# A change to a kernel

A Trainium2 kernel in Tile. Each change is traced through the code before it is run; then its result is given, and at the end why.

## The inputs

From the reference program:

~~~python
D_MODEL = 1024
BATCH = 1
SEQ = 1024
DEPTH = 2
HEAD_DIM = 64
SB_HEADS = 4
MLA_HEADS = 6
MLA_Q_RANK = 256
MLA_KV_RANK = 128
MLA_NOPE = 64
MLA_ROPE = 32
MLA_V = 64
MLA_QK = MLA_NOPE + MLA_ROPE
ROPE_THETA = 10000.0
SW_HEADS = 6
SW_KV_HEADS = 2
WINDOW = 128
REL_BUCKETS = 32
REL_MAX_DIST = 128
BLOCK = 128
D_FF = 2816
CONV_W = 3
EPS = 1e-6
NEG = -1e30
D_MIX = SB_HEADS * HEAD_DIM + MLA_HEADS * MLA_V + SW_HEADS * HEAD_DIM
IN_SPLITS = (SB_HEADS * HEAD_DIM, SB_HEADS * HEAD_DIM, SB_HEADS * HEAD_DIM,
             MLA_Q_RANK, MLA_KV_RANK, MLA_ROPE,
             SW_HEADS * HEAD_DIM, SW_KV_HEADS * HEAD_DIM, SW_KV_HEADS * HEAD_DIM)
D_IN = 3 * SB_HEADS * HEAD_DIM + MLA_Q_RANK + MLA_KV_RANK + MLA_ROPE + (SW_HEADS + 2 * SW_KV_HEADS) * HEAD_DIM
kernel_name = 'hybrid_sb_mla_swa_convffn_block'
~~~

The reference program's inputs, by name, type and shape:

~~~text
x: float32 [1, 1024, 1024]
c: float32 [1, 1024]
positions: int32 [1, 1024]
rel_table: float32 [32, 6]
norm1_g: float32 [2, 1024]
norm2_g: float32 [2, 1024]
w_ada: float32 [2, 1024, 6144]
b_ada: float32 [2, 6144]
w_in: float32 [2, 1024, 1824]
mla_cq_g: float32 [2, 256]
w_uq: float32 [2, 256, 576]
mla_ckv_g: float32 [2, 128]
w_ukv: float32 [2, 128, 768]
mla_qn_g: float32 [2, 96]
mla_kn_g: float32 [2, 96]
sw_qn_g: float32 [2, 64]
sw_kn_g: float32 [2, 64]
sw_sinks: float32 [2, 6]
w_out: float32 [2, 1024, 1024]
w_up: float32 [2, 1024, 5632]
conv_w: float32 [2, 3, 5632]
conv_b: float32 [2, 5632]
w_down: float32 [2, 2816, 1024]
~~~

## The kernel

This version passes the check below. Parts that the changes do not touch are left out, as marked.

~~~python
import math
from contextlib import ExitStack
import numpy as np
import concourse.bass as bass
import concourse.tile as tile
from concourse import bass_utils, mybir
from concourse.masks import make_identity
from concourse._compat import with_exitstack
F32 = mybir.dt.float32
F32R = mybir.dt.float32r
BF16 = mybir.dt.bfloat16
I32 = mybir.dt.int32
# ... lines 13 to 17 left out
P = 128
S = 1024
D = 1024
NB = S // P
KB = D // P
DEPTH = 2
NF = 22
# ... lines 25 to 27 left out
G2 = 11
W5 = 4
WHL = 8
WRAW = 3
HP = 60
LA_M = 3
LA_SB = 1
LA_SW = 2
KA = 4
KN = 1
C_N1, C_N2, C_BADA, C_CW, C_CB = 0, 8, 16, 64, 196
C_CQG, C_CKVG, C_QN, C_KN, C_SQ, C_SK = 240, 242, 243, 244, 245, 246
# ... lines 40 to 43 left out
def hybrid_trunk(ctx, tc, x, cT, pos, rel, w_ada, w_sbqk, w_g3, w_g1, w_g2, w_uq, w_ukv,
# ... lines 45 to 47 left out
    const = ctx.enter_context(tc.tile_pool(name="const", bufs=1))
    sml = ctx.enter_context(tc.tile_pool(name="sml", bufs=2))
    big = ctx.enter_context(tc.tile_pool(name="big", bufs=G4))
    wp = ctx.enter_context(tc.tile_pool(name="wp", bufs=WHL))
# ... lines 52 to 54 left out
    def g4(shape, dt=F32, name="g"):
        return big.tile(shape, dt, tag="g4", name=name)
    def g2(shape, dt=F32, name="h"):
        return big.tile(shape, dt, tag="g2", bufs=G2, name=name)
    def w5(shape, dt=F32, name="w"):
        return big.tile(shape, dt, tag="w5", bufs=W5, name=name)
    def psA(name="pa"):
        return ps.tile([P, S], F32, tag="A", bufs=1, name=name)
    def psB(name="pb"):
        return ps.tile([P, 512], F32, tag="B", bufs=3, name=name)
    def psD(name="pd"):
        return ps.tile([P, 512], F32, tag="D", bufs=3, name=name)
    def mm(o, lh, rh, start, stop):
        pe.matmul(o, lh, rh, start=start, stop=stop)
    def mm3(o, lh, rh, first, last):
        mm(o, lh[0], rh[0], first, False)
        mm(o, lh[0], rh[1], False, False)
        mm(o, lh[1], rh[0], False, last)
    def f(ap):
        return ap.bitcast(F32)
    ident = const.tile([P, P], F32, name="ident")
# ... lines 76 to 84 left out
    for n, (step, base, cm) in enumerate(((-1, -1, 1), (-1, 0, 1), (1, 0, -1))):
# ... lines 86 to 116 left out
    ang = g2([P, NB, 16], name="ang")
    kk = g2([P, NB, 16], name="kk")
# ... lines 119 to 125 left out
    for dst, shift in ((sinT, 0.0), (cosT, 0.25)):
# ... lines 127 to 135 left out
        last_silu.append(act.activation(dst[:], dst[:], AF.Sin))
# ... lines 137 to 139 left out
    x0 = dtile([KB, P, S], F32, "x0")
    x1 = [dtile([KB, P, 512], F32, f"x1_{X}") for X in range(2)]
    LX = [(l, X) for l in range(DEPTH) for X in range(2)]
# ... lines 143 to 149 left out
    d_mix = {(l, X, fb): dtile([P, 2, 512], F32R, f"dmix{l}{X}{fb}") for l, X in LX for fb in range(KB)}
    def dma(o, i):
        o, i = (t.bitcast(F32) if t.dtype == F32R else t for t in (o, i))
        nc.sync.dma_start(o, i)
# ... lines 154 to 161 left out
    def after(ins, prev):
        for p in prev:
            tc.add_manual_dep(ins.ins, p.ins.name, mybir.DependencyInfo(
                mybir.DependencyClass.NoSync, mybir.DependencyReason.DATA), reason="act table order")
    def split_raw(raw, shape, name, lo_eng=None, new=None, prev=()):
        new = new or (lambda n: wp.tile(shape, F32R, tag="whl", name=n))
        hi, lo = new(f"{name}_h"), new(f"{name}_l")
        after(act.copy(hi[:], raw[:]), prev)
        (lo_eng or pool).tensor_tensor(lo[:], raw[:], f(hi[:]), op=ALU.subtract)
        return hi, lo
    def split_w(dram_ap, shape, name, lo_eng=None, new=None):
        raw = wp.tile(shape, F32, tag="wraw", bufs=WRAW, name=f"{name}_r")
        dma(raw[:], dram_ap)
        return split_raw(raw, shape, name, lo_eng, new)
    def junk():
        return sml.tile([P, 256], BF16, tag="junk", bufs=1, name="junk")
    def step(cost, fn, *args):
        return (cost, lambda: fn(*args))
    def run(steps):
        for _, fn in steps:
            fn()
    def merge(main, fill):
        tm, tf = sum(c for c, _ in main), sum(c for c, _ in fill)
        out, i, am, af = [], 0, 0.0, 0.0
        for s in main:
            out.append(s)
            am += s[0]
            while i < len(fill) and af * tm <= tf * am:
                af += fill[i][0]
# ... lines 191 to 215 stand in the diff
            dve.scalar_tensor_tensor(acc[:], raw[:], sil[:, k:k + 1], acc[:],
                                     op0=ALU.mult, op1=ALU.add)
        if k == KB - 1:
            for hf in range(2):
                q = psB(f"adat{l}_{g}_{hf}")
                for j in range(4):
                    jj = hf * 4 + j
                    pe.transpose(q[:, j * P:(j + 1) * P], acc[:, jj * P:(jj + 1) * P], ident[:])
                c0 = g * 8 + hf * 4
                m = mods[l][:, c0:c0 + 4]
                dve.tensor_reduce(m, q[:].rearrange("p (a b) -> p a b", b=P), axis=AX.X, op=ALU.add)
                dve.tensor_tensor(m, m, colt[l][:, C_BADA + c0:C_BADA + c0 + 4], op=ALU.add)
                if g in (1, 4):
                    o = (0 if g == 1 else 8) + hf * 4
                    gcol = (C_N1 if g == 1 else C_N2) + hf * 4
                    dve.scalar_tensor_tensor(amod[l][:, o:o + 4], m, 1.0, colt[l][:, gcol:gcol + 4],
                                             op0=ALU.add, op1=ALU.mult)
    def ada_steps(l, gs):
        return [(0.1, lambda g=g, k=k: ada_step(l, g, k)) for g in gs for k in range(KB)]
# ... lines 235 to 237 left out
    def norm_steps(l, which, X):
        st = {}
        def sums():
            acc = g2([P, 512], name=f"nacc{l}{which}{X}")
            act.activation(acc[:], xsl(X, 0), AF.Square)
            for k in range(1, KB):
                sq = g2([P, 512], name=f"nsq{k}")
                act.activation(sq[:], xsl(X, k), AF.Square)
                dve.tensor_tensor(acc[:], acc[:], sq[:], op=ALU.add)
            q = psB(f"nms{l}{which}{X}")
            for b in range(4):
                mm(q[:, b:b + 1], acc[:, b * P:(b + 1) * P], ones[:, 0:1], True, True)
            v = sml.tile([P, 4], F32, tag="nv", name="nv")
            dve.tensor_scalar(v[:], q[:, 0:4], 1.0 / D, EPS, op0=ALU.mult, op1=ALU.add)
            rsqrt(v[:], 4)
            t = g2([P, 4, P], name="nt")
            dve.tensor_tensor(t[:], ident[:].unsqueeze(1).to_broadcast([P, 4, P]),
                              v[:].unsqueeze(2).to_broadcast([P, 4, P]), op=ALU.mult)
            r = st["r"] = psB(f"nr{l}{which}{X}")
            mm(r[:], ones[:], t[:].rearrange("p a b -> p (a b)"), True, True)
            hs[l, which, X] = ([], [])
        def pair(kp):
            hi = g4([P, 2, 512], F32R, name=f"hh{X}_{kp}")
            lo = g4([P, 2, 512], F32R, name=f"hl{X}_{kp}")
            for j in range(2):
                k = kp * 2 + j
                o = (0 if which == 1 else 8) + k
                a = amod[l][:, o:o + 1]
                o = (0 if which == 1 else 24) + k
                b = mods[l][:, o:o + 1]
                xr = g2([P, 512], name="nxr")
                dve.tensor_tensor(xr[:], xsl(X, k), st["r"][:], op=ALU.mult)
                act.activation(hi[:, j, :], xr[:], AF.Identity, scale=a, bias=b)
                if j:
                    act.activation(xr[:], xr[:], AF.Identity, scale=a, bias=b)
                else:
                    dve.tensor_scalar(xr[:], xr[:], a, b, op0=ALU.mult, op1=ALU.add)
                (dve if j else pool).tensor_tensor(lo[:, j, :], xr[:], f(hi[:, j, :]), op=ALU.subtract)
            hs[l, which, X][0].append(hi)
            hs[l, which, X][1].append(lo)
        return [(1.0, sums)] + [step(0.0, pair, kp) for kp in range(4)]
    def hslice(h, k, c0=0, n=512):
        return (h[0][k // 2][:, k % 2, c0:c0 + n], h[1][k // 2][:, k % 2, c0:c0 + n])
    def combine(o, n, targets, name):
# ... lines 282 to 284 left out
        act.copy(tmp[row0:row0 + 64, :n], o[oth:oth + 64, :n])
        for (_, ap, c, cn) in targets:
            dve.tensor_tensor(ap, o[row0:row0 + 64, c:c + cn], tmp[row0:row0 + 64, c:c + cn], op=ALU.add)
    def mix_out(l, X, fb, src):
        t = g4([P, 2, 512], F32R, name=f"mixo{fb}")
# ... lines 290 to 293 left out
    def proj(l, X):
        col, row = colt[l], rowt[l]
        st = {}
# ... lines 297 to 332 left out
        def sb_block(m):
            wh, wl = split_w(w_sbqk[l, m], [P, KB, P], f"wsb{m}", lo_eng=dve if m % 2 else pool)
# ... lines 335 to 421 left out
        def lat_w(g):
# ... lines 423 to 429 left out
        def up_proj(g, b):
            if b == 0:
                st["ssm", g] = sml.tile([P, 4, 6], F32, tag="ssm", name="ssm")
                st["q", g] = w5([P, 4, 3, 96], name=f"q{g}")
                st["k", g] = w5([P, 4, 3, 98], name=f"k{g}")
                pool.memset(st["k", g][:, :, :, 96:98], 1.0)
            if b % 2 == 0:
                st["v", g] = g4([P, 2, 3, P], F32R, name=f"v{g}_{b}")
            ssm = st["ssm", g]
            bs = slice(b * P, (b + 1) * P)
            la = [st["lat", fb] for fb in range(3)]
            q = psB(f"mq{b}_{g}")
            for k in range(2):
                mm3(q[:, :288], (la[k][:, 0, bs], la[k][:, 1, bs]), st["wq", g][k], k == 0, k == 1)
            q3 = q[:, :288].rearrange("p (h d) -> p h d", d=96)
            qd = st["q", g][:, b]
            act.copy(qd, q3)
# ... lines 447 to 449 left out
            kv = psB(f"mkv{b}_{g}")
            mm3(kv[:, :384], (la[2][:, 0, bs], la[2][:, 1, bs]), st["wkv", g], True, True)
            kv3 = kv[:, :384].rearrange("p (h d) -> p h d", d=P)
            kd = st["k", g][:, b, :, 0:64]
            act.copy(kd, kv3[:, :, 0:64])
# ... lines 455 to 458 left out
            act.copy(vd[:, :, 0:64], kv3[:, :, 64:128])
            dve.tensor_tensor(vd[:, :, 64:128], kv3[:, :, 64:128], f(vd[:, :, 0:64]), op=ALU.subtract)
            if b % 2:
                dma(d_mv[l, X, g][:, b - 1:b + 1], st["v", g][:])
        def qk_apply(g):
# ... lines 464 to 469 left out
            ts = slice(X * 4, X * 4 + 4)
# ... lines 471 to 485 left out
        def ml_operand(hd, qk):
            g, r = hd // 3, hd % 3
            src, gcol, nr, dst = ((st["q", g], C_QN, 96, d_mq), (st["k", g], C_KN, 97, d_mk))[qk]
            t = g4([97, 2, 512], F32R, name=f"mop{hd}")
            q = psB(f"mt{hd}_{qk}")
            for b in range(4):
                pe.transpose(q[0:nr, b * P:(b + 1) * P], src[:, b, r, 0:nr], ident[:])
            act.activation(t[0:nr, 0, :], q[0:nr, :], AF.Copy, scale=col[0:nr, gcol:gcol + 1])
            dve.scalar_tensor_tensor(t[0:96, 1, :], q[0:96, :], col[0:96, gcol:gcol + 1], f(t[0:96, 0, :]),
                                     op0=ALU.mult, op1=ALU.subtract)
            d = dst[l, X, hd]
            dma(d[0, 0:nr, :], t[0:nr, 0, :])
            dma(d[1, 0:96, :], t[0:96, 1, :])
        c1, c2, c3, cs = 4.2, 5.1, 3.9, 5.1
        G1 = [step(c1, tm_block, "wg1", w_g1, 416, b, ev1) for b in range(4)]
        G2 = [step(c2, tm_block, "wg2", w_g2, 512, b, ev2) for b in range(4)]
        SB = [step(cs, sb_block, m) for m in range(4)]
        G3 = [step(c3, tm_block, "wg3", w_g3, 384, b, ev3) for b in range(4)]
        lat = [step(0, lat_rstd), step(0, rope_key), step(0, lat_w, 0)]
        lat += [step(0, lat_scale, b) for b in range(4)]
        lat += [step(0.7, lat_transpose, fb) for fb in range(3)]
        ups = [[step(1.3, up_proj, g, b) for b in range(4)] + [step(0, qk_apply, g)] for g in range(2)]
        ops = [[step(0.8, ml_operand, 3 * g + r, qk) for r in range(3) for qk in range(2)] for g in range(2)]
        sw = [step(0, sw_rstd)] + [step(0.7, sw_operand, r) for r in range(4)]
        return G1, G2, SB + G3, sw, lat + ups[0] + [step(0, lat_w, 1)], ops[0] + ups[1] + ops[1]
    def mixers(l, X):
        col, row = colt[l], rowt[l]
        LK = 512 * (X + 1)
        keyt = g4 if X else g2
        mix = {}
        sw = {}
        def sw_load(g):
            q = sw["q", g] = []
            for r in range(3):
                t = g2([P, 512], F32R, name=f"swq{r}{g}")
                dma(t[:], d_sw[l, X, r][g])
                q.append(t)
            k2 = sw["k", g] = g4([P, 640], F32R, name=f"swk{g}")
            kl = sw["kl", g] = g4([64, 640], F32R, name=f"swkl{g}")
            v = sw["v", g] = g4([P, 5, P], F32R, name=f"swv{g}")
            src = [(1, X, slice(P, 640), slice(0, 512))]
            if X:
                src.append((0, 0, slice(0, P), slice(384, 512)))
            for n, Y, ds, ss in src:
                for p in range(2):
                    dma(k2[p * 64:p * 64 + 64, ds], d_sw[l, Y, 3][g, 0:64, ss])
                dma(kl[0:64, ds], d_sw[l, Y, 3][g, 64:128, ss])
                dma(v[:, 1:5] if n else v[:, 0:1], (d_vsw[l, Y][:] if n else d_vsw[l, Y][:, 3:4])[:, :, g, :])
            t = sw["b", g] = g4([P, 3, 256], name=f"bias{g}")
            for r in range(3):
                base = tz[g * 3 + r]
                dma(t[:, r, :], bass.AP(base.tensor, base.offset + 127, [[383, P], [1, 256]]))
            if g == 0:
                for r in range(3):
                    mix[5 + r] = g2([P, 512], name=f"mix{5 + r}")
                ns = sw["ns"] = sml.tile([P, 6], F32, tag="nsink", name="nsink")
                dve.tensor_scalar(ns[:], row[:, R_SINK:R_SINK + 6], -1.0, None, op0=ALU.mult)
        def sw_front(n, g):
            head = X == 0 and n == 0
            k0 = P if head else n * P
            W, bo = (P, P) if head else (256, 0)
            st = psA(f"sw{n}_{g}")
            s = sw["s", n, g] = g4([P, 3, 256], name=f"sws{n}_{g}")
            s3 = st[:, :768].rearrange("p (r k) -> p r k", k=256)
            ks = slice(k0, k0 + 256)
            for r in range(3):
                q_ = sw["q", g][r][:, n * P:(n + 1) * P]
                mm(s3[:, r, :], q_, sw["k", g][:, ks], r != 1, False)
                mm(s3[:, r, :], q_[0:64], sw["kl", g][0:64, ks], False, r != 0)
# ... lines 555 to 558 left out
            with tc.high_priority(HP):
                dve.tensor_tensor(s[:, :, :W], s3[:, :, :W], sw["b", g][:, :, bo:bo + W], op=ALU.add)
                dve.tensor_reduce(m[:], s[:, :, :W], axis=AX.X, op=ALU.max, negate=True)
                dve.tensor_tensor(m[:], m[:], sw["ns"][:, 3 * g:3 * g + 3], op=ALU.min)
                for r in range(3):
                    act.activation(s[:, r, :W], s[:, r, :W], AF.Exp, bias=m[:, r:r + 1],
                                   accum_out=sm[:, r:r + 1])
            dve.tensor_tensor(e[:], sk, m[:], op=ALU.add)
            act.activation(e[:], e[:], AF.Exp)
# ... lines 568 to 596 stand in the diff
            q2 = g2([P, 512], F32R, name=f"sbq{hd}")
            k2 = keyt([P, LK], F32R, name=f"sbk{hd}")
            kl = keyt([64, LK], F32R, name=f"sbkl{hd}")
            v = keyt([P, 4 * (X + 1), P], F32R, name=f"sbv{hd}")
            dma(q2[:], d_sb[l, X, m][r])
            for Y in range(X + 1):
                ys = slice(Y * 512, Y * 512 + 512)
                src = d_sb[l, Y, 2 + m]
                for p in range(2):
                    dma(k2[p * 64:p * 64 + 64, ys], src[r, 0:64])
                dma(kl[:, ys], src[r, 64:128])
                dma(v[:, Y * 4:Y * 4 + 4], d_vsb[l, Y][:, :, hd, :])
            sbo[hd] = (q2, k2, kl, v)
        def sb_front(hd, u):
            q2, k2, kl, _ = sbo[hd]
            pr = []
            for i in (2 * u, 2 * u + 1):
                L = (i + 1) * P
                qs = slice((i - 4 * X) * P, (i - 4 * X) * P + P)
                st = psA(f"sb{hd}_{i}")
                for c in range(0, L, 512):
# ... lines 618 to 620 left out
                    mm(st[:, c:c + nn], q2[:, qs], k2[:, c:c + nn], True, False)
                    mm(st[:, c:c + nn], q2[0:64, qs], kl[:, c:c + nn], False, not diag)
                    if diag:
                        mm(st[:, L - P:L], identb[:], mask_strict[:], False, True)
                w = keyt([P, LK], name=f"sbw{hd}_{i}")
                a = keyt([P, LK], name=f"sba{hd}_{i}")
                with tc.high_priority(HP):
                    act.activation(a[:, :L], st[:, :L], AF.Sigmoid, scale=-1.0)
                    act.activation(w[:, :L], st[:, :L], AF.Sigmoid)
                dve.tensor_tensor_scan(a[:, 0:L][:, ::-1], a[:, 0:L][:, ::-1],
                                       one1[:].to_broadcast([P, L]), 1.0, op0=ALU.mult, op1=ALU.mult)
# ... lines 632 to 668 stand in the diff
            c = (u - 2 * X) * 256
            combine(o, 256, [(r0, mix[fb][r0:r0 + 64, c:c + 256], 0, 256)], name)
# ... lines 671 to 685 stand in the diff
            q = g4([97, 2, 512], F32R, name=f"mlq{hd}")
            kh = keyt([97, LK], F32R, name=f"mlkh{hd}")
            kl = keyt([96, LK], F32R, name=f"mlkl{hd}")
            v = w5([P, 9, P], F32R, name=f"mlv{hd}")
            pool.memset(f(v[:, 8, :]), 1.0)
            dma(q[0:96], d_mq[l, X, hd][:, 0:96, :].rearrange("a p n -> p a n"))
            for Y in range(X + 1):
                ys = slice(Y * 512, Y * 512 + 512)
                dma(kh[:, ys], d_mk[l, Y, hd][0])
                dma(kl[:, ys], d_mk[l, Y, hd][1, 0:96])
                dma(v[:, Y * 4:Y * 4 + 4], d_mv[l, Y, g][:, :, r, :])
            mlo[hd] = (q, kh, kl, v)
        def row_max(hd, i):
# ... lines 699 to 702 left out
            for c in range(0, L, 512):
                sp = psB(f"mm{hd}_{i}")
# ... lines 705 to 707 left out
                mm(sp[:, 0:nn], q[0:96, 0, i * P:(i + 1) * P], kh[0:96, c:c + nn], True, not diag)
                if diag:
                    mm(sp[:, n - P:n], identb[:], mask_causal[:], False, True)
                with tc.high_priority(HP):
                    dve.tensor_reduce(mxs[hd][:, c // 512, i:i + 1], sp[:, :n], axis=AX.X, op=ALU.max)
        def max_row(hd):
            mx = mxs[hd]
            if X:
                dve.tensor_tensor(mx[:, 0], mx[:, 0], mx[:, 1], op=ALU.max)
            q = psB(f"mr{hd}")
            for i in range(4):
# ... lines 719 to 725 stand in the diff
            i0 = max(j - 4 * X, 0)
            c0 = min(i0 * P, 256)
            sp = psB(f"ms{hd}_{j}")
            ks = slice(j * P, (j + 1) * P)
            diag = j >= 4 * X
            mm(sp[:, c0:], kh[:, ks], q[:, 0, c0:], True, False)
            mm(sp[:, c0:], kh[0:96, ks], q[0:96, 1, c0:], False, False)
            mm(sp[:, c0:], kl[:, ks], q[0:96, 0, c0:], False, not diag)
            if diag:
                mm(sp[:, i0 * P:i0 * P + P], identb[:], mask_causalT[:], False, True)
            v0 = i0 * P
            pf = sml.tile([P, 512], F32, tag="pf", bufs=2, name="pf")
            pt = mpt[hd, j] = g4([P, 2, 512], F32R, name="mpt")
            with tc.high_priority(HP):
                act.activation(pf[:, v0:], sp[:, v0:], AF.Exp)
            if j % 2:
                act.copy(pt[:, 0, v0:], pf[:, v0:])
                dve.tensor_tensor(pt[:, 1, v0:], pf[:, v0:], f(pt[:, 0, v0:]), op=ALU.subtract)
            else:
                dve.tensor_copy(pt[:, 0, v0:], pf[:, v0:])
                pool.tensor_tensor(pt[:, 1, v0:], pf[:, v0:], f(pt[:, 0, v0:]), op=ALU.subtract)
        def pv_back(hd, j):
# ... lines 748 to 750 left out
            pt = mpt.pop((hd, j))
            v = mlo[hd][3]
            vv = bass.AP(v.tensor, v.offset + j * P, [list(v.ap[0]), [(8 - j) * P, 2], [1, P]])
            for i in range(max(j - 4 * X, 0), 4):
                for part in range(2):
                    mm(o[:, i * 256:(i + 1) * 256], pt[:, part, i * P:(i + 1) * P], vv,
                       j == 0 and part == 0 and i % 2 == 0,
                       j == 4 * X + i and part == 1 and i % 2 == 1)
        def pv_out(hd):
            if hd % 2 == 0:
                mixtm[hd // 2] = g2([P, 4, P], name=f"mixtm{hd}")
            mt = mixtm[hd // 2]
            o4 = mo.pop(hd)[:].rearrange("p (a b) -> p a b", b=256)
            rs = sml.tile([P, 4], F32, tag="rs4", bufs=2, name="rs4")
            dve.reciprocal(rs[:], o4[:, :, 128])
            tmp = sml.tile([P, 4, 64], F32, tag="otmp", name="otm")
            act.copy(tmp[:], o4[:, :, 64:128])
            dve.tensor_tensor(tmp[:], o4[:, :, 0:64], tmp[:], op=ALU.add)
            dve.tensor_tensor(mt[:, :, (hd % 2) * 64:(hd % 2) * 64 + 64], tmp[:],
                              rs[:].unsqueeze(2).to_broadcast([P, 4, 64]), op=ALU.mult)
            if hd % 2:
                fb = 2 + hd // 2
                q = psB(f"mxt{fb}")
                for j in range(4):
                    pe.transpose(q[:, j * P:(j + 1) * P], mt[:, j, :], ident[:])
# ... lines 776 to 803 stand in the diff
        def load():
            xt[X] = []
            for kp in range(4):
                t = g4([P, 2, 512], name=f"x_{l}_{X}_{kp}")
                src = x0[2 * kp:2 * kp + 2, :, X * 512:X * 512 + 512] if l == 0 else x1[X][2 * kp:2 * kp + 2]
                dma(t[:], src.rearrange("k p n -> p k n"))
                xt[X].append(t)
        def weights(m):
            if m < KB:
# ... lines 813 to 819 stand in the diff
            weights(m + 1)
            wh, wl = st["w"].pop(m)
            q = psD(f"wo{m}")
            for n, k in enumerate(order):
                t = st["mix"][k]
                mm3(q[:], (wh[:, k, :], wl[:, k, :]), (t[:, 0, :], t[:, 1, :]), n == 0, n == KB - 1)
            dve.scalar_tensor_tensor(xsl(X, m), q[:], gate1[:, m:m + 1], xsl(X, m), op0=ALU.mult, op1=ALU.add)
        return [step(0, load), step(0, weights, 0)], [step(0, load_mix)] + [step(5.1, block, m) for m in range(KB)]
    def ffn(l):
        col = colt[l]
        gate2 = mods[l][:, 40:48]
        ups_all, done, wts = [], [], {}
        def up_w(n):
            if n < len(ups_all):
                (fi, X), gv = ups_all[n]
                key = fi, gv, n if n and ups_all[n - 1] != ((fi, 1 - X), gv) else n - 1
                if key not in wts:
                    wts[key] = split_w(w_up[l, gv * NF + fi], [P, KB, P], f"wu{fi}_{gv}")
                return wts[key]
        def up(n, cv):
            wh, wl = up_w(n)
            up_w(n + 1)
            e, gv = ups_all[n]
            fi, X = e
            mb = gv * NF + fi
            h = hs[l, 2, X]
            q = psD(f"up{fi}_{gv}")
            for k in range(KB):
                mm3(q[:], (wh[:, k, :], wl[:, k, :]), hslice(h, k), k == 0, k == KB - 1)
            c = cv[e, gv] = g2([P, 512], name=f"cv{fi}_{gv}")
            cw = [col[:, C_CW + j * 44 + mb:C_CW + j * 44 + mb + 1] for j in range(3)]
            act.activation(c[:], q[:], AF.Identity, scale=cw[2], bias=col[:, C_CB + mb:C_CB + mb + 1])
            dve.scalar_tensor_tensor(c[:, 1:], q[:, :511], cw[1], c[:, 1:], op0=ALU.mult, op1=ALU.add)
            dve.scalar_tensor_tensor(c[:, 2:], q[:, :510], cw[0], c[:, 2:], op0=ALU.mult, op1=ALU.add)
            if X == 0:
                dve.tensor_copy(ubound[:, mb, :], q[:, 510:512])
# ... lines 856 to 871 stand in the diff
                if fi not in wd:
                    wd[fi] = split_w(w_down[l, fi * P:(fi + 1) * P, :], [P, D], f"wd{fi}")
        def down(g, ents, wd, X, m):
            use = [e for e in g if e[1] == X]
            ms = slice(m * P, (m + 1) * P)
            q = psD(f"dn{X}_{m}")
# ... lines 878 to 901 stand in the diff
    def emit_out(X, b):
        t = g4([P, D], name=f"outt{b}")
        for kh in range(2):
            q = psD(f"outp{b}_{kh}")
            for k in range(4):
                pe.transpose(q[:, k * P:(k + 1) * P], xsl(X, kh * 4 + k)[:, b * P:(b + 1) * P], ident[:])
            (dve.tensor_copy if kh else act.copy)(t[:, kh * 512:kh * 512 + 512], q[:])
        bb = X * 4 + b
        dma(out[bb * P:(bb + 1) * P, :], t[:])
    def spill(X):
        for kp in range(4):
            dma(x1[X][2 * kp:2 * kp + 2].rearrange("k p n -> p k n"), xt[X][kp][:])
    ubound = const.tile([P, 44, 2], F32, name="ubound")
    def bias_tables():
        relt = g2([33, 6], name="relt")
        dve.memset(relt[32:33, :], 1.0)
        dma(relt[0:32, :], rel)
        oht = g2([33, 384], name="oht")
        dma(oht[:], onehot)
        rep = g4([33, 6, P], name="rep")
        dve.tensor_copy(rep[:], relt[:].unsqueeze(2).to_broadcast([33, 6, P]))
        for h in range(6):
            q = psB(f"tzp{h}")
            mm(q[:, :384], rep[:, h, :], oht[:], True, True)
            t = g2([P, 384], name="tz")
            act.copy(t[:], q[:, :384])
            dma(tz[h], t[:])
    def first_weights():
        raws = []
        for kp in range(4):
            raw = wp.tile([P, 2, 416], F32, tag="wraw", bufs=WRAW, name=f"wg1{kp}_r") if kp < WRAW else g4([P, 2, 416], name="wg1_r")
            dma(raw[:], w_g1[0, kp * 256:(kp + 1) * 256, :].rearrange("(k p) n -> p k n", p=P))
# ... lines 934 to 941 stand in the diff
        if b < 4:
            t = w5([P, KB, P], name="xT0")
            t = [t[:, 0:4], t[:, 4:8]]
        else:
            t = [g2([P, 4, P], name="xT0")[:] for _ in range(2)]
        act.activation(sqj[:], xin[b][:], AF.Square, accum_out=xss[:, b:b + 1])
        for kh in range(2):
            q = psD(f"xtp{b}_{kh}")
            for k in range(4):
                kk_ = kh * 4 + k
                pe.transpose(q[:, k * P:(k + 1) * P], xin[b][:, kk_ * P:(kk_ + 1) * P], ident[:])
            spl = act.copy(t[kh], q[:].rearrange("p (k n) -> p k n", n=P))
            dma(x0[kh * 4:kh * 4 + 4, :, b * P:(b + 1) * P].rearrange("k p n -> p k n"), t[kh])
# ... lines 955 to 959 left out
    for e in first[:8]:
        ada_step(0, *e[:2], raw=e[2])
    w1_first = [split_raw(raw, [P, 2, 416], f"wg1{kp}", pool, prev=[spl]) for kp, raw in enumerate(w1_raw)]
    for e in first[8:]:
        ada_step(0, *e[:2], raw=e[2])
    def first_half(X):
        hs[0, 1, X] = his, los = [], []
        def pair(kp):
            hi = g4([P, 2, 512], F32R, name=f"hh{X}_{kp}")
            lo = g4([P, 2, 512], F32R, name=f"hl{X}_{kp}")
            for j in range(2):
                k = kp * 2 + j
                q = psB(f"xn{k}_{X}")
                for b in range(4):
                    pe.transpose(q[:, b * P:(b + 1) * P], xin[X * 4 + b][:, k * P:(k + 1) * P], ident[:])
                a, b_ = amod[0][:, k:k + 1], mods[0][:, k:k + 1]
                xr = g2([P, 512], name="nxr")
# ... lines 977 to 981 left out
                (dve if j else pool).tensor_tensor(lo[:, j, :], xr[:], f(hi[:, j, :]), op=ALU.subtract)
            his.append(hi)
            los.append(lo)
        return [step(1.5, pair, kp) for kp in range(4)]
    NP_ = KA + KN
    for l in range(DEPTH):
        if l == 0:
            run(first_half(0))
            n1B = first_half(1)
            ada = ada_steps(0, range(2, 6))
        else:
            n1B = norm_steps(l, 1, 1)
            ada = []
        pA, pB = proj(l, 0), proj(l, 1)
        mA, mB = mixers(l, 0), mixers(l, 1)
# ... lines 997 to 1017 stand in the diff
        if l + 1 < DEPTH:
            spill(0)
            run(merge(fB[19:] + tail, norm_steps(l + 1, 1, 0)))
            spill(1)
        else:
            run(merge(fB[19:] + tail, [step(1.2, emit_out, 0, b) for b in range(4)]))
# ... lines 1024 to 1028 left out
def _layout(inp):
# ... lines 1030 to 1032 left out
    o["cT"] = A("c")[0].reshape(KB, P).T
# ... lines 1034 to 1038 left out
    part = [w_in[:, :, sp[i]:sp[i + 1]] for i in range(9)]
# ... lines 1040 to 1042 left out
    o["w_sbqk"] = mblocks(np.concatenate([part[0], part[1]], 2))
    o["w_g3"] = np.concatenate([part[2], part[8]], 2)
    o["w_g1"] = np.concatenate([part[3], part[4], part[5]], 2)
    swq = part[6].reshape(DEPTH, D, 2, 3, 64).transpose(0, 1, 3, 2, 4).reshape(DEPTH, D, 384)
    o["w_g2"] = np.concatenate([swq, part[7]], 2)
# ... lines 1048 to 1054 left out
    cb = lambda v: v.reshape(DEPTH, -1, P).transpose(0, 2, 1)
# ... lines 1056 to 1058 left out
    o["cols"] = np.concatenate(
        [cb(A("norm1_g")), cb(A("norm2_g")), cb(A("b_ada")),
         cb(A("conv_w")[:, 0]), cb(A("conv_w")[:, 1]), cb(A("conv_w")[:, 2]), cb(A("conv_b")),
         cb(A("mla_cq_g")), cb(A("mla_ckv_g")), pad96(A("mla_qn_g")), pad96(A("mla_kn_g")),
# ... lines 1063 to 1081 left out
def kernel(**inputs):
# ... lines 1083 to 1086 left out
    for n in _ORDER:
        a = lay[n]
        arrays[f"in_{n}_dram"] = a
        args.append(nc.dram_tensor(f"in_{n}_dram", a.shape, mybir.dt.from_np(a.dtype), kind="ExternalInput").ap())
# ... lines 1091 to 1095 left out
~~~

## The check

Each version is built for the chip and then run in the instruction-level simulator with its race detector on. The run must end, and the outputs must be finite and agree with the reference within bounds. A version can fail by a data race, a semaphore race, a deadlock, NaN or inf, wrong values, a read of memory that it has not written, or a refusal by the build. The simulator fills memory that was never written with NaN and refuses most reads of bytes that still belong to an earlier tile. Tile gives a tile its slot at its first write; tiles of one tag take their slots in the order in which the code first writes them, while other ready work may be reordered; a deadlock over slots is found when the kernel is built. The race detector takes semaphore waits and drains, with what follows from them, as order. Queue order serves between TensorE's matmuls and transposes, except in the row-tile case below; on another engine it does not order a compute instruction's write after an earlier compute instruction's read, whatever the distance. It also counts as data races, when nothing orders them, two engines on one PSUM bank and 32-partition quadrant, reads included; two matmuls from different row tiles of one tiling mode into one bank and quadrant; and two Pool instructions in which different Q7 cores both read or both write the same 16 partitions, the cores being counted from each operand's start partition. A wait on an engine's compute instruction covers its earlier compute instructions. Most reads of SBUF or PSUM bytes last written under another tensor's name are refused, padding included.

## Change 1, to the kernel above

~~~diff
--- before.py
+++ after.py
@@ -191,25 +191,30 @@
                 out.append(fill[i])
                 i += 1
         return out + fill[i:]
-    def pipeline(units, front, back, ahead, cf, cb):
-        out = [step(cf, front, *u) for u in units[:ahead]]
-        for n, un in enumerate(units):
-            if n + ahead < len(units):
-                out.append(step(cf, front, *units[n + ahead]))
-            out.append(step(cb, back, *un))
+    def pipeline(units, stages):
+        out = []
+        for t in range(len(units) + max(lag for _, lag, _ in stages)):
+            for fn, lag, c in stages:
+                if 0 <= t - lag < len(units):
+                    out.append(step(c, fn, *units[t - lag]))
         return out
+    def spread(base, fill, i0, i1):
+        i0, i1 = max(i0, 0), max(i1, 0)
+        return base[:i0] + [x for i in range(i0, i1 + 1) for x in
+                            [s for n, s in enumerate(fill) if i0 + n * (i1 - i0) // max(len(fill), 1) == i] + base[i:i + 1]] + base[i1 + 1:]
     mods = [const.tile([P, 48], F32, name=f"mods{l}") for l in range(DEPTH)]
     amod = [const.tile([P, 16], F32, name=f"amod{l}") for l in range(DEPTH)]
     ada_acc = {}
     def ada_load(l, g, k, own):
         raw = (g4([P, 1024], name=f"ada{l}_{g}_{k}") if own else
+               wp.tile([P, 1024], F32, tag="whl", name=f"ada{l}_{g}_{k}") if own is False else
                wp.tile([P, 1024], F32, tag="wraw", bufs=WRAW, name=f"ada{l}_{g}_{k}"))
         dma(raw[:], w_ada[l, k * P:(k + 1) * P, g * 1024:(g + 1) * 1024])
         return raw
-    def ada_step(l, g, k, own=False, raw=None):
+    def ada_step(l, g, k, own=None, raw=None):
         raw = raw or ada_load(l, g, k, own)
         if k == 0:
-            acc = ada_acc[g] = (g4 if l == 0 else w5)([P, 1024], name=f"adac{l}_{g}")
+            acc = ada_acc[g] = g4([P, 1024], name=f"adac{l}_{g}")
             dve.tensor_scalar(acc[:], raw[:], sil[:, 0:1], None, op0=ALU.mult)
         else:
             acc = ada_acc[g]
@@ -568,29 +573,34 @@
             dve.tensor_tensor(sm[:], sm[:], e[:], op=ALU.add)
             dve.reciprocal(sm[:], sm[:])
             pool.tensor_tensor(s[:, :, :W], s[:, :, :W], sm[:].unsqueeze(2).to_broadcast([P, 3, W]), op=ALU.mult)
-        def sw_back(n, g):
-            head = X == 0 and n == 0
-            nk = 1 if head else 2
-            rs = slice(g * 64, g * 64 + 64)
+        def sw_mid(n, g):
             s = sw.pop(("s", n, g))
-            o = psB(f"swo{n}_{g}")
-            for kx in range(nk):
+            sw["p", n, g] = []
+            for kx in range(1 if X == 0 and n == 0 else 2):
                 tp = psB(f"swp{n}_{g}_{kx}")
                 for r in range(3):
                     pe.transpose(tp[:, r * P:(r + 1) * P], s[:, r, kx * P:(kx + 1) * P], ident[:])
                 pt = g4([P, 2, 384], F32R, name="swpt")
                 act.copy(pt[:, 0, :], tp[:, :384])
                 dve.tensor_tensor(pt[:, 1, :], tp[:, :384], f(pt[:, 0, :]), op=ALU.subtract)
-                vv = sw["v", g][:, n + kx + (1 if head else 0), :]
+                sw["p", n, g].append(pt)
+        def sw_back(n, g):
+            rs = slice(g * 64, g * 64 + 64)
+            o = psB(f"swo{n}_{g}")
+            pts = sw.pop(("p", n, g))
+            for kx, pt in enumerate(pts):
+                vv = sw["v", g][:, n + 2 - len(pts) + kx, :]
                 for part in range(2):
-                    mm(o[:, :384], vv, pt[:, part, :], kx == 0 and part == 0, kx == nk - 1 and part == 1)
+                    mm(o[:, :384], vv, pt[:, part, :], kx == 0 and part == 0, kx == len(pts) - 1 and part == 1)
             combine(o, 384, [(g * 64, mix[5 + r][rs, n * P:(n + 1) * P], r * P, P) for r in range(3)],
                     f"sw{n}_{g}")
             if (n, g) == (3, 1):
                 for r in range(3):
                     mix_out(l, X, 5 + r, mix[5 + r][:])
-        SW = pipeline([(n, g) for g in range(2) for n in range(4)], sw_front, sw_back, LA_SW, 0.7, 1.0)
-        SW = [step(0, sw_load, 0)] + SW[:6] + [step(0, sw_load, 1)] + SW[6:]
+        SW = pipeline([(n, g) for g in range(2) for n in range(4)],
+                      [(sw_front, 0, 0.7), (sw_mid, LA_SW, 0.5), (sw_back, LA_SW + 1, 0.6)])
+        SW0 = [step(0, sw_load, 0)]
+        SW = SW[:5] + [step(0, sw_load, 1)] + SW[5:]
         sbo, sb_p = {}, {}
         def sb_load(hd):
             m, r = hd // 2, hd % 2
@@ -632,37 +642,42 @@
                 pool.tensor_tensor(w[:, :L - 1], w[:, :L - 1], a[:, 1:L], op=ALU.mult)
                 pr.append(w)
             sb_p[hd, u] = pr
-        def sb_back(hd, u):
-            p0, p1 = sb_p.pop((hd, u))
+        sb_t, sb_o = {}, {}
+        def sb_mid(hd, u, j):
+            p0, p1 = sb_p[hd, u]
+            last = j == u
+            name = f"sb{hd}_{u}_{j}"
+            tp = psB(f"t_{name}")
+            pt = sb_t[hd, u, j] = g4([P, 2, 512], F32R, name=f"pt_{name}")
+            if not last:
+                order = [(2 * j, 0), (2 * j, 1), (2 * j + 1, 0), (2 * j + 1, 1)]
+                c0 = 0
+            else:
+                order = [None, (2 * j + 1, 1), (2 * j, 0), (2 * j, 1)]
+                c0 = P
+                sb_p.pop((hd, u))
+            for c, e in enumerate(order):
+                if e is not None:
+                    src = (p0, p1)[e[1]]
+                    pe.transpose(tp[:, c * P:(c + 1) * P], src[:, e[0] * P:(e[0] + 1) * P], ident[:])
+            if last:
+                pool.memset(f(pt[:, :, 0:P]), 0.0)
+            act.copy(pt[:, 0, c0:], tp[:, c0:])
+            dve.tensor_tensor(pt[:, 1, c0:], tp[:, c0:], f(pt[:, 0, c0:]), op=ALU.subtract)
+        def sb_back(hd, u, j):
             v = sbo[hd][3]
             name = f"sb{hd}_{u}"
-            o = psB(f"o_{name}")
-            first = True
-            for j in range(u + 1):
-                last = j == u
-                tp = psB(f"t_{name}_{j}")
-                pt = g4([P, 2, 512], F32R, name=f"pt_{name}_{j}")
-                if not last:
-                    order = [(2 * j, 0), (2 * j, 1), (2 * j + 1, 0), (2 * j + 1, 1)]
-                    c0 = 0
-                    kbs = (2 * j, 2 * j + 1)
-                else:
-                    order = [None, (2 * j + 1, 1), (2 * j, 0), (2 * j, 1)]
-                    c0 = P
-                    kbs = (2 * j + 1, 2 * j)
-                for c, e in enumerate(order):
-                    if e is not None:
-                        src = (p0, p1)[e[1]]
-                        pe.transpose(tp[:, c * P:(c + 1) * P], src[:, e[0] * P:(e[0] + 1) * P], ident[:])
-                if last:
-                    pool.memset(f(pt[:, :, 0:P]), 0.0)
-                act.copy(pt[:, 0, c0:], tp[:, c0:])
-                dve.tensor_tensor(pt[:, 1, c0:], tp[:, c0:], f(pt[:, 0, c0:]), op=ALU.subtract)
-                for i, kb in enumerate(kbs):
-                    for part in range(2):
-                        mm(o[:, 0:256], v[:, kb, :], pt[:, part, i * 256:(i + 1) * 256], first,
-                           last and i == 1 and part == 1)
-                        first = False
+            if j == 0:
+                sb_o[hd, u] = psB(f"o_{name}")
+            o = sb_o[hd, u]
+            pt = sb_t.pop((hd, u, j))
+            last = j == u
+            for i, kb in enumerate((2 * j + 1, 2 * j) if last else (2 * j, 2 * j + 1)):
+                for part in range(2):
+                    mm(o[:, 0:256], v[:, kb, :], pt[:, part, i * 256:(i + 1) * 256], j == i == part == 0,
+                       last and i == 1 and part == 1)
+            if not last:
+                return
             fb, r0 = hd // 2, (hd % 2) * 64
             if fb not in mix:
                 mix[fb] = g2([P, 512], name=f"mix{fb}")
@@ -671,15 +686,19 @@
             if hd % 2 and u == 2 * X + 1:
                 mix_out(l, X, fb, mix[fb][:])
         units = [(hd, u) for hd in range(4) for u in (2 * X, 2 * X + 1)]
-        SB = pipeline(units, sb_front, sb_back, LA_SB, 1.0 + X, 1.5 + 2 * X)
-        loads = [step(0, sb_load, hd) for hd in range(4)]
-        out = []
-        for n, s in enumerate(SB):
-            if n in (1, 5, 9):
-                out.append(loads[1 + n // 4])
-            out.append(s)
-        SW = SW[:-4] + loads[:1] + SW[-4:]
-        SB = out
+        SB = [step(1.0 + X, sb_front, *units[i]) for i in range(LA_SB)]
+        lag = []
+        for n, (hd, u) in enumerate(units):
+            if n in (0, 2, 4):
+                SB.append(step(0, sb_load, 1 + n // 2))
+            if n + LA_SB < len(units):
+                SB.append(step(1.0 + X, sb_front, *units[n + LA_SB]))
+            for j in range(u + 1):
+                SB.append(step(0.4, sb_mid, hd, u, j))
+                SB += lag
+                lag = [step(0.5, sb_back, hd, u, j)]
+        SB += lag
+        SW = SW[:-4] + [step(0, sb_load, 0)] + SW[-4:]
         mlo, mxs, mo, mixtm, mpt = {}, {}, {}, {}, {}
         def ml_load(hd):
             g, r = hd // 3, hd % 3
@@ -719,7 +738,7 @@
                 pe.transpose(q[0:1, i * P:(i + 1) * P], mx[:, 0, i:i + 1], ident[:])
             act.activation(mlo[hd][0][96:97, 0, :], q[0:1, :], AF.Copy, scale=-1.0)
         def head_front(hd):
-            return ([step(0, ml_load, hd)] if hd else []) + ([step(0.3 + 0.25 * X, row_max, hd, i) for i in range(4)] +
+            return ([step(0.3 + 0.25 * X, row_max, hd, i) for i in range(4)] +
                     [step(0.2, max_row, hd)])
         def pv_front(hd, j):
             q, kh, kl, _ = mlo[hd]
@@ -776,28 +795,28 @@
                 t = g4([P, 2, 512], F32R, name=f"mixo{fb}")
                 act.copy(t[:, 0, :], q[:])
                 dve.tensor_tensor(t[:, 1, :], q[:], f(t[:, 0, :]), op=ALU.subtract)
-                dma(d_mix[l, X, fb][:], t[:])
+                if fb < 4:
+                    dma(d_mix[l, X, fb][:], t[:])
+                else:
+                    last_mix[X] = t
         nj = 4 * X + 4
         allseq = [(hd, j) for hd in range(6) for j in range(nj)]
         fronts = [step(0.5, pv_front, *e) for e in allseq]
-        SB = SB[:-4] + [step(0, ml_load, 0)] + SB[-4:]
-        ML = head_front(0) + fronts[:LA_M]
-        for hd in range(6):
-            steps = []
-            for j in range(nj):
-                n = hd * nj + j
-                main = []
-                if n + LA_M < len(fronts):
-                    main.append(fronts[n + LA_M])
-                main.append(step(0.8, pv_back, hd, j))
-                if j == nj - 1:
-                    main.append(step(0.3, pv_out, hd))
-                steps.append(main)
-            fill = head_front(hd + 1) if hd < 5 else []
-            cut = nj - LA_M
-            ML += merge([s for m_ in steps[:cut] for s in m_], fill)
-            ML += [s for m_ in steps[cut:] for s in m_]
-        return SW, SB, ML
+        pv = []
+        for n, e in enumerate(allseq):
+            if n + LA_M < len(allseq):
+                pv.append(fronts[n + LA_M])
+            pv.append(step(0.8, pv_back, *e))
+            if e[1] == nj - 1:
+                pv.append(step(0.3, pv_out, e[0]))
+        per = 2 * nj + 1
+        for hd in range(5, 0, -1):
+            i1 = hd * per - 2 * LA_M - 3
+            pv = spread(pv, head_front(hd), i1 - 8, i1)
+            pv = spread(pv, [step(0, ml_load, hd)], i1 - 12, i1 - 12)
+        SB = SB[:-6] + [step(0, ml_load, 0)] + SB[-6:]
+        return SW0, SW, SB, head_front(0) + fronts[:LA_M] + pv
+    last_mix = {}
     def out_proj(l, X):
         st = {"w": {}, "mix": {}}
         gate1 = mods[l][:, 16:24]
@@ -813,7 +832,8 @@
                 st["w"][m] = split_w(w_out[l, m], [P, KB, P], f"wo{m}", lo_eng=dve if m % 2 else pool)
         order = (5, 6, 7, 0, 1, 2, 3, 4)
         def load_mix():
-            for fb in order:
+            st["mix"][4] = last_mix[X]
+            for fb in order[:-1]:
                 t = st["mix"][fb] = g4([P, 2, 512], F32R, name=f"mixi{fb}")
                 dma(t[:], d_mix[l, X, fb][:])
         def block(m):
@@ -856,16 +876,18 @@
             else:
                 dve.scalar_tensor_tensor(c[:, 0:2], ubound[:, mb, :], cw[0], c[:, 0:2], op0=ALU.mult, op1=ALU.add)
                 dve.scalar_tensor_tensor(c[:, 0:1], ubound[:, mb, 1:2], cw[1], c[:, 0:1], op0=ALU.mult, op1=ALU.add)
-        def glu(g, cv, ents):
+        def glu(g, cv, ents, joint):
             for e in g:
                 act.activation(cv[e, 0][:], cv[e, 0][:], AF.Silu)
-            for e in g:
+            if joint:
+                pair = [w5([P, 2, 512], F32R, name=f"a{g[0][0]}") for _ in range(2)]
+            for n, e in enumerate(g):
                 v = cv[e, 1]
                 dve.tensor_tensor(v[:], cv[e, 0][:], v[:], op=ALU.mult)
-                ah = g2([P, 512], F32R, name=f"ah{e[0]}")
-                al = g2([P, 512], F32R, name=f"al{e[0]}")
-                act.copy(ah[:], v[:])
-                pool.tensor_tensor(al[:], v[:], f(ah[:]), op=ALU.subtract)
+                ah, al = ([t[:, n] for t in pair] if joint else
+                          [g2([P, 512], F32R, name=f"a{e[0]}")[:] for _ in range(2)])
+                act.copy(ah, v[:])
+                pool.tensor_tensor(al, v[:], f(ah), op=ALU.subtract)
                 ents[e] = ah, al
         def down_w(g, wd):
             for fi, _ in g:
@@ -878,24 +900,31 @@
             for n, e in enumerate(use):
                 wh, wl = wd[e[0]]
                 ah, al = ents[e]
-                mm3(q[:], (wh[:, ms], wl[:, ms]), (ah[:], al[:]), n == 0, n == len(use) - 1)
+                mm3(q[:], (wh[:, ms], wl[:, ms]), (ah, al), n == 0, n == len(use) - 1)
             dve.scalar_tensor_tensor(xsl(X, m), q[:], gate2[:, m:m + 1], xsl(X, m), op0=ALU.mult, op1=ALU.add)
         def downs(g, ents):
             wd = {}
             Xs = sorted({e[1] for e in g})
-            c = 0.65 * len(g) / len(Xs)
+            c = 1.3
             return [step(0, down_w, g, wd)] + [step(c, down, g, ents, wd, X, m) for X in Xs for m in range(KB)]
         pend = []
         def group(g):
-            joint = g[0][1] != g[1][1]
+            joint = len(g) == 4
             n0 = len(ups_all)
             cv, ents = {}, {}
-            ups_all.extend([(e, gv) for gv in range(2) for e in g] if joint else
-                           [(e, gv) for e in g for gv in range(2)])
-            ups = [step(5.1, up, n0 + i, cv) for i in range(4)]
+            if joint:
+                ups_all.extend((e, gv) for h2 in (g[:2], g[2:]) for gv in range(2) for e in h2)
+            else:
+                ups_all.extend((e, gv) for e in g for gv in range(2))
+            ups = [step(5.1, up, n0 + i, cv) for i in range(2 * len(g))]
+            if joint:
+                ups.insert(4, step(0, glu, g[:2], cv, ents, True))
+                ups.append(step(0, glu, g[2:], cv, ents, True))
+            else:
+                ups.append(step(0, glu, g, cv, ents, False))
             prev = pend.pop() if pend else []
             pend.append(downs(g, ents))
-            return ups[:1] + prev[:1] + ups[1:2] + prev[1:] + ups[2:] + [step(0, glu, g, cv, ents)]
+            return ups[:1] + prev[:1] + ups[1:2] + prev[1:] + ups[2:]
         def flush():
             return pend.pop()
         return group, flush, up_w
@@ -934,8 +963,7 @@
             raws.append(raw)
         return raws
     w1_raw = first_weights()
-    first = [(g, k, ada_load(0, g, k, True)) for k in range(KB) for g in (0, 1)][:14]
-    first += [(g, 7, None) for g in (0, 1)]
+    first = [(g, k, ada_load(0, g, k, k >= 4)) for k in range(KB) for g in (0, 1)]
     sqj = g4([P, D], BF16, name="xsq")
     xss = sml.tile([P, NB], F32, tag="xss", bufs=1, name="xss")
     for b in range(NB):
@@ -997,21 +1025,20 @@
         oA, oB = out_proj(l, 0), out_proj(l, 1)
         group, flush, up_w = ffn(l)
         fA = [s for p in range(NP_) for s in group([(2 * p, 0), (2 * p + 1, 0)])]
-        fJ = [s for fi in range(2 * NP_, NF) for s in group([(fi, 0), (fi, 1)])]
+        fJ = [s for fi in range(2 * NP_, NF, 2) for s in group([(fi + i, X) for i in range(2) for X in range(2)])]
         fB = [s for p in range(NP_) for s in group([(2 * p, 1), (2 * p + 1, 1)])]
         tail = flush()
         main = pA[0] + ([step(0, bias_tables)] if l == 0 else []) + merge(pA[1] + pA[2], pA[4])
         run(merge(main, ada[:12]))
-        run(merge(pA[5] + pA[3], n1B))
+        run(merge(pA[3] + mA[0] + pA[5], n1B))
         main = pB[0] + pB[1] + merge(pB[2], pB[3])
-        run(merge(merge(main, mA[0] + mA[1] + mA[2]), ada[12:]))
-        run(oA[0])
-        run(merge(oA[1], mB[0]))
-        run(merge(norm_steps(l, 2, 0), pB[4] + pB[5]))
+        att = merge(mA[1] + mA[2] + mA[3], ada[12:])
+        run(merge(main[:-2], att) + oA[0] + mB[0] + main[-2:])
+        run(merge(oA[1], pB[4]))
+        run(merge(norm_steps(l, 2, 0), merge(pB[5], mB[1])))
         nw = len(fA) * KA // NP_
-        run(merge(fA[:nw], mB[1] + mB[2]))
-        run(oB[0])
-        run(merge(oB[1], []))
+        run(merge(fA[:nw - 3], mB[2] + mB[3]) + oB[0] + fA[nw - 3:nw])
+        run(oB[1])
         run(merge(fA[nw:], norm_steps(l, 2, 1)))
         run(merge(fJ, ada_steps(1, range(6)) if l == 0 else []))
         run(fB[:19])
~~~

### Trace

1. The diff, hunk by hunk.
 - `pipeline` takes stages with lags. `spread` is new. `ada_load` gains a "whl" variant. `ada_step` puts `acc` in tag g4 always.
 - `sw_back` splits into `sw_mid` (psB `tp`, g4 `pt`) and `sw_back` (psB `o`). `sw_load(0)` moves into its own list, `SW0`.
 - `sb_back` splits into `sb_mid` and `sb_back` per `j`, with `o` (psB) held across them. The loads of the next heads move.
 - `head_front` loses `ml_load`. `pv` is built by `spread`. The fb 4 mix tile stays in SBUF through `last_mix`.
 - `mixers` returns four lists: SW0, SW, SB, ML.
 - `load_mix` reloads seven tiles.
 - `glu`, `downs` and `group` handle four entries, with w5 pairs.
 - `first` loads sixteen ada tiles, eight in whl and eight in g4.
 - The layer schedule is reordered: `mA[0]`, `mB[0]`, `oA[0]`, `main[:-2]` and `main[-2:]`.

2. `pipeline` for SW has 8 units and lags 0, 2, 3. The list begins f0, f1, f2, m0, f3, m1, b0, f4. `SW[:5] + [sw_load(1)]` puts the second load after f3, the last front of g = 0, and before f4, the first of g = 1. At t = 10 only b7 remains. For V in `sw_back`, `n + 2 - len(pts) + kx` gives 1 for the head block (len 1, n = 0) and n + kx otherwise, as before. This closes.

3. SB for X = 0: does `sb_mid` pop too early? `sb_p.pop` occurs at `j == u`, the last mid of the unit. `sb_back(j)` follows `sb_mid(j)` by one mid. The start flag `j == i == part == 0` is true once per `o`, and the stop flag once, at j = u, i = 1, part = 1. The last block order (2j+1, 2j) matches the columns [zero, p1 of 2j+1] and [p0, p1 of 2j]. Values close.

4. g2 slots in SB, X = 0 (11 slots). At `sb_load(3)` (n = 4), head 2 holds 4, head 1's `v` 1, `mix[0]` 1 and the two `w` of (2,0) 2. That is 8, and the load wants 4, so 12. Is this a deadlock? `sb_mid(2,0,0)` releases both `w` and needs no g2 tile. `sb_back(1,1,1)` releases `v`. Its `combine` tmp is allocated in lines left out, so this cannot be closed in full; on the printed lines the slots come free.

5. `spread` for X = 0: nj = 4, per = 9. The first `pv_front` of head hd sits at hd*9 - 7, and i1 = hd*9 - 9. With five fills, offsets n*8//5 are 0, 1, 3, 4, 6, all before that front. For hd = 1 the bounds clamp to 0. The load is inserted afterwards at 0, so `ml_load(1)` precedes `row_max(1)`. For hd = 3 the load lands at 6, before pv_back(0,3) at 7: `mlv` of heads 0, 1, 2, 3 is four, and W5 is 4. For hd = 5 the load at 24 leaves heads 2 to 5, again four. For X = 1 (per 17) the load lands at (hd-2)*17 + 13, with three `mlv` live. This closes.

6. FFN: six joint groups, fi = 10, 12, ..., 20. In `up_w`, X = 1 follows (fi, 0) of the same gv and takes key n-1; X = 0 takes n. The keys agree. `prev` (17 steps) stands wholly before `ups[2:]`, so the four w5 pair tiles of the previous group are read before the `glu` at index 4 writes new ones. whl: one up weight (2), `down_w` (4) and the next up weight (2) make 8, equal to WHL. `fB[:19]` is 1 + 1 + 1 + 16, which ends with the joint downs. This closes.

7. `last_mix`: `pv_out(5)` has fb = 2 + 5//2 = 4 and sets `last_mix[X]`. `load_mix` runs in `oA[1]` and `oB[1]`, after `mA[3]` and `mB[3]`. The other seven are still stored. This closes.

8. The new schedule: `run(merge(main[:-2], att) + oA[0] + mB[0] + main[-2:])`. Which steps are `main[-2:]`? `main` is `pB[0] + pB[1] + merge(pB[2], pB[3])`, with `pB[2]` = SB + G3 and `pB[3]` = sw. The costs of `pB[2]` are 4 × 5.1 + 4 × 3.9 = 36.0; sw costs 0 + 4 × 0.7 = 2.8. `merge` takes a fill while `af * tm <= tf * am`. Cumulative am is 5.1, 10.2, 15.3, 20.4, 24.3, 28.2, 32.1, 36.0.
 - At 5.1 the bound on af is 0.397: `sw_rstd` (af 0) and `sw_operand(0)` (af 0) go in, then af = 0.7.
 - At 10.2 the bound is 0.793: `sw_operand(1)`, af = 1.4.
 - At 20.4 the bound is 1.587: `sw_operand(2)`, af = 2.1.
 - At 24.3 the bound is 1.89: none. At 28.2 it is 2.193: `sw_operand(3)`, af = 2.8.
 - After 32.1 and 36.0 nothing is left.

 So the list ends with G3 b = 2 and G3 b = 3, and these two are `main[-2:]`.

9. What does `mB[0]` read? It is `SW0 = [step(0, sw_load, 0)]` for X = 1. Its sources `d_sw[l, 1, ...]` come from the sw operands, all issued by step 8. It also issues `dma(v[:, 1:5] if n else ..., (d_vsw[l, Y][:] ...)[:, :, g, :])` with Y = X = 1, which reads all four token blocks of the window V.

10. Who writes `d_vsw[l, 1]`? `_layout` gives `w_g3 = concat(part[2], part[8])`; part[8] is the last of IN_SPLITS, the window V, and no other projection weight carries it. `w_g1` has parts 3, 4, 5 and `w_g2` has window Q and part 7. The V of token blocks 2 and 3 is therefore first computed by `tm_block("wg3", w_g3, 384, b, ev3)` at b = 2 and 3. The body of `ev3` is left out, but whatever it stores, V of those blocks does not exist before its matmuls, and those are traced after `sw_load(0)`.

11. Could Tile order the read after the later write? Dependencies follow the traced order: the load is traced first, so the later store gets a write-after-read edge, which puts it behind the load. In layer 0, `d_vsw[0, 1]` has no earlier writer for blocks 2 and 3, since the dictionaries shown are keyed per (l, X) and this hunk adds no other store. The load reads DRAM never written, which the simulator fills with NaN. `sw["v", 0]` then feeds `mm(o[:, :384], vv, ...)`.

12. Does X = 0 share this? `run(merge(main, ada[:12]))` issues all of `pA[2]`, and `pA[3] + mA[0]` follows. It does not. Before the change, `mB[0]` ran after the whole of `main`, so the fault is new.

13. The fault of steps 8 to 11 is on every schedule, since the program order itself is wrong. The possible slot shortage of step 4, and the longer hold of the three `swq` g2 tiles of `sw_load(0)` through `pB[4]`, rest on unseen lines and are only possible. The forecast is a read of never-written DRAM by `sw_load(0)` at X = 1; the nearest alternative label is the NaN that it carries on.

Verdict before the run: it reads memory that it has not written, or goes out of bounds (chance of passing: 5 in 100).

### Result

The version produced NaN or inf.

~~~text
NonfiniteError: dvsw01_198 has 65536 nan elements, 100%
~~~

## Trying a fix

Steps 8 to 11 found it: `dvsw01_198` is `d_vsw[0, 1]`, and 65536 = 128 × 4 × 128 is one group's read. At 100%, even blocks 0 and 1 are missing, so `ev3` likely stores only after b = 3. `mB[0]` must follow `main[-2:]`.

~~~diff
--- before.py
+++ after.py
@@ -1034,5 +1034,5 @@
         main = pB[0] + pB[1] + merge(pB[2], pB[3])
         att = merge(mA[1] + mA[2] + mA[3], ada[12:])
-        run(merge(main[:-2], att) + oA[0] + mB[0] + main[-2:])
+        run(merge(main[:-2], att) + oA[0] + main[-2:] + mB[0])
         run(merge(oA[1], pB[4]))
         run(merge(norm_steps(l, 2, 0), merge(pB[5], mB[1])))
~~~

Both remaining G3 steps now precede the load, so its read of `d_vsw[l, 1]` is ordered after the store in both layers. `oA[0]` and the early load before `oA[1]` stay. No tile is added; the window tiles are claimed after those of `main[-2:]`, which should ease slots. The build already accepted the tighter order. What remains is a fault that the NaN hid, or a deadlock from the changed claim order in left-out lines. Chance of passing: 85 in 100.

The patched version passed the check.

The run confirms the order: with `main[-2:]` ahead of `mB[0]`, outputs are finite and agree with the reference; the patched version was not run on a chip. It does not confirm the try's guess about `ev3`, whose body is left out. The patch cures the fault. It puts all the loads of `sw_load(0)` behind the last two G3 blocks in program order. Only the load of `v` reads what those blocks compute, so deferring that DMA alone would be another mend; it was not run.

## Why change 1 failed

Tile takes dependencies in program order: a load that the code places before its producer does not wait for that write, and here no earlier write had filled `d_vsw[l, 1]`. Before the change, the whole of `main` ran ahead of the list with `sw_load(0)`, and that order alone protected the read. NaN is the simulator's fill. A chip would read whatever bytes the DRAM held and compute the attention from them, so it is harmed too.

The trace in hindsight. The forecast of a failure and its cause were right, but the label was not: the verdict named a read of unwritten memory, and the run reports NaN, which step 13 gave as the nearest alternative. Steps 8 to 11 decided it and hold, with step 8's hand merge placing G3 b = 2 and 3 last. Recounts agree: the totals 36.0 and 2.8, the bounds 0.397, 0.793, 1.587, 1.89 and 2.193, and the 19 entries of `fB[:19]`.

Step 10 could not see the body of `ev3` and allowed for that by arguing only from the matmuls; the message adds that all four blocks were missing. Step 4 stayed open on the unseen tmp in `combine`, and step 13 on g2 pressure. The failing version reached simulation, so neither made a build deadlock there. The patched version leaves the SB loads of step 4 as they were and still holds the window tiles through `pB[4]`, and it passes the check.

To carry over. When a change reorders steps, check that every read still stands after the write whose value it needs in program order. Where a slice such as `main[-2:]` holds back the tail of a merged list, work out by hand which steps land in it, and check that nothing placed ahead of the tail needs what they write.
